# Gated-linear-attention state update: both head pairs merged into one step across four PSUM banks, with a new slot spacing in the unit schedule

A Trainium2 kernel in raw Bass for eight cores, reviewed for correctness before it was run.

## The reference

~~~python
import jax, jax.numpy as jnp
from jax import lax
import numpy as np
D_MODEL = 1024
BATCH = 8
SEQ = 4096
DEPTH = 2
CHUNK = 64
GLA_HEADS = 4
KEY_WIDTH = D_MODEL // 2
VAL_WIDTH = D_MODEL
HEAD_K = KEY_WIDTH // GLA_HEADS
HEAD_V = VAL_WIDTH // GLA_HEADS
GATE_RANK = 16
GATE_TAU = 16.0
CONV_CH = D_MODEL
CONV_WIDTH = 3
FFN_HIDDEN = -(-8 * D_MODEL // (3 * 256)) * 256
IN_WIDTH = 2 * KEY_WIDTH + 2 * VAL_WIDTH + GATE_RANK + 3 * CONV_CH + 2 * D_MODEL
NORM_EPS = 1e-6
kernel_name = "gla_shortconv_gated_hybrid"
def _split_points():
    sizes = (KEY_WIDTH, KEY_WIDTH, VAL_WIDTH, VAL_WIDTH, GATE_RANK,
             CONV_CH, CONV_CH, CONV_CH, D_MODEL, D_MODEL)
    return tuple(int(v) for v in np.cumsum(sizes)[:-1])
def rmsnorm(x, g):
    xf = x.astype(jnp.float32)
    y = xf * lax.rsqrt(jnp.mean(xf * xf, axis=-1, keepdims=True) + NORM_EPS)
    return (y * g.astype(jnp.float32)).astype(x.dtype)
def gla_chunk_causal(q, k, v, log_a):
    b_sz, s_len = q.shape[0], q.shape[1]
    n_chunks = s_len // CHUNK
    def to_chunks(t):
        return t.astype(jnp.float32).reshape(b_sz, n_chunks, CHUNK, GLA_HEADS, t.shape[-1]).transpose(1, 0, 3, 2, 4)
    qc, kc, vc, lc = to_chunks(q), to_chunks(k), to_chunks(v), to_chunks(log_a)
    cum = jnp.cumsum(lc, axis=3)
    cum_end = cum[:, :, :, -1:, :]
    kd = kc * jnp.exp(cum_end - cum)
    gamma = jnp.exp(cum_end[:, :, :, 0, :])
    def step(state, inp):
        q_i, kd_i, v_i, g_i = inp
        state = g_i[..., None] * state + jnp.einsum('bhlk,bhlv->bhkv', kd_i, v_i)
        o_i = jnp.einsum('bhlk,bhkv->bhlv', q_i, state)
        return state, o_i
    s0 = jnp.zeros((b_sz, GLA_HEADS, HEAD_K, HEAD_V), jnp.float32)
    _, o = lax.scan(step, s0, (qc, kd, vc, gamma))
    return o.transpose(1, 0, 3, 2, 4).reshape(b_sz, s_len, GLA_HEADS, HEAD_V)
def causal_depthwise_conv(u, w, bias):
    rhs = w.astype(u.dtype)[:, None, :]
    y = lax.conv_general_dilated(u, rhs, window_strides=(1,), padding=[(CONV_WIDTH - 1, 0)],
                                 dimension_numbers=('NWC', 'WIO', 'NWC'),
                                 feature_group_count=u.shape[-1])
    return y + bias.astype(u.dtype)
def setup_inputs(seed: int = 0) -> dict:
    key = jax.random.key(seed)
    ks = jax.random.split(key, 20)
    def nrm(k, shape, scale):
        return jax.random.normal(k, shape, jnp.float32) * scale
    def gain(k, shape):
        return 1.0 + 0.02 * jax.random.normal(k, shape, jnp.float32)
    return {
        "x": nrm(ks[0], (BATCH, SEQ, D_MODEL), 1.0),
        "norm1_g": gain(ks[1], (DEPTH, D_MODEL)),
        "w_in": nrm(ks[2], (DEPTH, D_MODEL, IN_WIDTH), D_MODEL ** -0.5),
        "w_fg2": nrm(ks[3], (DEPTH, GATE_RANK, KEY_WIDTH), GATE_RANK ** -0.5),
        "b_fg": nrm(ks[4], (DEPTH, KEY_WIDTH), 0.01),
        "gla_norm_g": gain(ks[5], (DEPTH, HEAD_V)),
        "w_oa": nrm(ks[6], (DEPTH, VAL_WIDTH, D_MODEL), VAL_WIDTH ** -0.5),
        "conv_w": nrm(ks[7], (DEPTH, CONV_WIDTH, CONV_CH), CONV_WIDTH ** -0.5),
        "conv_b": nrm(ks[8], (DEPTH, CONV_CH), 0.01),
        "w_ob": nrm(ks[9], (DEPTH, CONV_CH, D_MODEL), CONV_CH ** -0.5),
        "w_o": nrm(ks[10], (DEPTH, D_MODEL, D_MODEL), D_MODEL ** -0.5),
        "norm2_g": gain(ks[11], (DEPTH, D_MODEL)),
        "w_ffn_gate": nrm(ks[12], (DEPTH, D_MODEL, FFN_HIDDEN), D_MODEL ** -0.5),
        "w_ffn_up": nrm(ks[13], (DEPTH, D_MODEL, FFN_HIDDEN), D_MODEL ** -0.5),
        "w_ffn_down": nrm(ks[14], (DEPTH, FFN_HIDDEN, D_MODEL), FFN_HIDDEN ** -0.5),
        "final_g": gain(ks[15], (D_MODEL,)),
    }
def reference(x, norm1_g, w_in, w_fg2, b_fg, gla_norm_g, w_oa, conv_w, conv_b, w_ob, w_o,
              norm2_g, w_ffn_gate, w_ffn_up, w_ffn_down, final_g):
    b_sz, s_len, _ = x.shape
    split_pts = _split_points()
    for l in range(DEPTH):
        h = rmsnorm(x, norm1_g[l])
        proj = jnp.einsum('bsd,de->bse', h, w_in[l])
        q, k, v, r, fz, gb_in, gc_in, cx, ga, gb = jnp.split(proj, split_pts, axis=-1)
        fg = jnp.einsum('bsr,rk->bsk', fz, w_fg2[l]) + b_fg[l]
        log_a = jax.nn.log_sigmoid(fg.astype(jnp.float32)) / GATE_TAU
        qh = q.reshape(b_sz, s_len, GLA_HEADS, HEAD_K) * (HEAD_K ** -0.5)
        kh = k.reshape(b_sz, s_len, GLA_HEADS, HEAD_K)
        vh = v.reshape(b_sz, s_len, GLA_HEADS, HEAD_V)
        ah = log_a.reshape(b_sz, s_len, GLA_HEADS, HEAD_K)
        o = gla_chunk_causal(qh, kh, vh, ah)
        o = o * lax.rsqrt(jnp.mean(o * o, axis=-1, keepdims=True) + NORM_EPS) * gla_norm_g[l].astype(jnp.float32)
        o = o.reshape(b_sz, s_len, VAL_WIDTH).astype(x.dtype) * jax.nn.silu(r)
        y_a = jnp.einsum('bsv,vd->bsd', o, w_oa[l])
        conv = causal_depthwise_conv(gc_in * cx, conv_w[l], conv_b[l])
        y_b = jnp.einsum('bsc,cd->bsd', gb_in * conv, w_ob[l])
        mix = jax.nn.sigmoid(ga) * y_a + jax.nn.sigmoid(gb) * y_b
        x = x + jnp.einsum('bsd,de->bse', mix, w_o[l])
        h2 = rmsnorm(x, norm2_g[l])
        hid = jax.nn.silu(jnp.einsum('bsd,df->bsf', h2, w_ffn_gate[l])) * jnp.einsum('bsd,df->bsf', h2, w_ffn_up[l])
        x = x + jnp.einsum('bsf,fd->bsd', hid, w_ffn_down[l])
    return rmsnorm(x, final_g)
~~~

## The kernel before

This version passed the check below.

Parts that the change does not touch are left out, as marked.

~~~python
import numpy as np
import concourse.bass as bass
import concourse.mybir as mybir
from concourse.bass_utils import run_bass_kernel_spmd
from contextlib import ExitStack
F32 = mybir.dt.float32
BF16 = mybir.dt.bfloat16
AF = mybir.ActivationFunctionType
ALU = mybir.AluOpType
D = 1024
KC = 8
T = 512
NTS = 4
DEPTH = 2
FF = 2816
NFC = 22
EPS = 1e-6
NW = 5
SLOT = 8 * 512
def block_list():
    bl = []
    for n, c0 in (("q", 0), ("v0", 1024), ("v1", 1536), ("k", 512), ("r0", 2048), ("r1", 2560)):
# ... lines 23 to 36 left out
BLOCKS = block_list()
BIDX = {b[0]: i for i, b in enumerate(BLOCKS)}
BOFF = np.cumsum([0] + [128 * b[1] * b[2] for b in BLOCKS]).tolist()
WTOT = BOFF[-1]
class Eng:
    def __init__(self, h, sem):
        self.h, self.sem, self.n, self.seen = h, sem, 0, {}
    def after(self, *toks):
        for tk in toks:
# ... lines 46 to 48 left out
            if self.seen.get(id(sem), 0) < val:
                self.h.wait_ge(sem, val)
                self.seen[id(sem)] = val
    def do(self, ins):
        ins.then_inc(self.sem, 1)
        self.n += 1
        return (self.sem, self.n)
class Ring:
    def __init__(self, items):
        self.free = [(x, None) for x in items]
    def take(self):
        return self.free.pop(0)
    def give(self, x, tok):
        self.free.append((x, tok))
class Unit:
    def __init__(self, cost, blk, fn, sep=0):
        self.cost, self.blk, self.fn, self.sep = cost, blk, fn, sep
def build_nc(S):
    NT = S // T
    NL = DEPTH * NT
    nc = bass.Bass("TRN2", target_bir_lowering=False)
    x_d = nc.dram_tensor("x", [D, S], F32, kind="ExternalInput").ap()
    w_d = nc.dram_tensor("w", [DEPTH, WTOT], F32, kind="ExternalInput").ap()
    wfg_d = nc.dram_tensor("wfg", [DEPTH, 128, 512], F32, kind="ExternalInput").ap()
    wz_d = nc.dram_tensor("wz", [128, DEPTH * 128], F32, kind="ExternalInput").ap()
    pk_d = nc.dram_tensor("pk", [128, 108], F32, kind="ExternalInput").ap()
    cst_d = nc.dram_tensor("cst", [128, 273], F32, kind="ExternalInput").ap()
    y_d = nc.dram_tensor("y", [D, S], F32, kind="ExternalOutput").ap()
    scr = nc.dram_tensor("scr", [DEPTH, WTOT], BF16).ap()
    xs_d = nc.dram_tensor("xs", [NT, 128, KC * T], F32).ap()
    with ExitStack() as es:
        newsem = lambda n: es.enter_context(nc.semaphore(n))
        sb = lambda n, s, d: es.enter_context(nc.sbuf_tensor("sb_" + n, s, d))
        pe = Eng(nc.tensor, newsem("s_pe"))
        act = Eng(nc.scalar, newsem("s_act"))
        dve = Eng(nc.vector, newsem("s_dve"))
        pool = Eng(nc.gpsimd, newsem("s_pool"))
        sp = Eng(nc.sync, newsem("s_sp"))
        V, A, P = nc.vector, nc.scalar, nc.tensor
        xT = [sb("xT%d" % i, [128, KC, T], F32) for i in range(3)]
        h1 = sb("h1", [128, KC, T], BF16)
        h2 = sb("h2", [128, KC, T], BF16)
        vog = sb("vog", [128, NTS, 1024], BF16)
        qT = sb("qT", [128, 4, T], BF16)
        kdf = sb("kd", [128, NTS * 512], BF16)
        kd = kdf[:, :].rearrange("p (a b) -> p a b", a=NTS)
        dgm = sb("dgm", [128, 4096], BF16)
        sgc = sb("sgc", [128, 4096], BF16)
        hid = sb("hid", [128, NFC, T], BF16)
        wsl = [sb("wsl%d" % i, [128, SLOT], BF16) for i in range(NW)]
        S32 = [sb("S32_%d" % h, [128, 256], F32) for h in range(4)]
        S16 = [sb("S16_%d" % i, [128, 256], BF16) for i in range(8)]
        gam_sem = newsem("gam_rows")
        wfg = sb("wfg", [128, DEPTH, 512], BF16)
        fzs = sb("fzs", [128, T], BF16)
        wz = sb("wz", [128, DEPTH, KC, 128], BF16)
        gam = sb("gam", [128, 32], F32)
        csb = [sb("csb%d" % i, [128, T], F32) for i in range(3)]
        ub = [sb("ub%d" % i, [128, T + 2], F32) for i in range(2)]
        sgb = [sb("sg%d" % i, [128, T], F32) for i in range(6)]
        sqb = [sb("sq%d" % i, [128, T], BF16) for i in range(2)]
        rstd = [sb("rstd%d" % i, [128, T], F32) for i in range(2)]
        ogtok = [sb("ogtok%d" % i, [128, 1024], BF16) for i in range(2)]
        sqj = sb("sqj", [128, 256], BF16)
        ss = [sb("ss%d" % i, [128, 4], F32) for i in range(2)]
        rs2 = [sb("rs2%d" % i, [128, 4], F32) for i in range(2)]
        halo = sb("halo", [128, KC, 2], F32)
        ident16 = sb("ident16", [128, 128], BF16)
        ones16 = sb("ones16", [128, 128], BF16)
        msk = sb("msk", [128, 145], F32)
        pk = sb("pk", [128, 108], F32)
        epsb = sb("epsb", [128, 1], F32)
        dec_v = dgm[:, :].bitcast(F32).rearrange("p (a b) -> p a b", a=4)
        grs_v = dgm[:, :].rearrange("p (a b) -> p a b", a=4)
        mix_v = dgm[:, :].rearrange("p (a b) -> p a b", a=8)
        spb_v = sgc[:, :].bitcast(F32).rearrange("p (a b) -> p a b", a=4)
        gbc_v = sgc[:, :].rearrange("p (a b) -> p a b", a=8)
        ogT_v = vog[:, :, :].rearrange("p a (c b) -> p a c b", c=8)
        pb = [es.enter_context(nc.psum_tensor("pb%d" % i, [128, 512], F32)) for i in range(8)]
        banks = Ring([0, 1, 2, 3])
        BU, BO = (4, 5), (6, 7)
        BN1, BN2, BN3 = 4, 5, 7
        sg = Ring(sgb[5:])
        cs = Ring(csb)
        sum_v = kdf[:, :].bitcast(F32).rearrange("p (a b) -> p a b", a=2)
        def pkc(c):
            return pk[:, c:c + 1]
        def load(q, dst, src, name):
            s = newsem(name)
            q.h.dma_start(out=dst, in_=src).then_inc(s, 16)
            return (s, 16)
        st = {}
        t_pk = load(act, pk[:], pk_d, "c_pk")
        t_wz32 = load(sp, rstd[1][:, 0:DEPTH * 128], wz_d, "c_wz")
        st["x", 0] = []
        for dc in range(KC):
            q = (sp, act)[dc % 2]
            st["x", 0].append(load(q, xT[0][:, dc, :], x_d[dc * 128:(dc + 1) * 128, 0:T], "x0_%d" % dc))
        t_msk = load(act, msk[:], cst_d[:, 128:273], "c_msk")
        t_wf32 = [load(act, sgb[1][:], wfg_d[0], "c_wfg0")]
        t_id = load(act, sgb[0][:, 0:128], cst_d[:, 0:128], "c_id")
        t_wf32.append(load(act, sgb[2][:], wfg_d[1], "c_wfg1"))
        t_ones = dve.do(V.memset(ones16[:], 1.0 / D))
        t_eps = dve.do(V.memset(epsb[:], EPS))
        dve.after(t_wz32)
        for l in range(DEPTH):
            code = rstd[1][:, l * 128:(l + 1) * 128].rearrange("p (kc j) -> p kc j", kc=KC)
            t_wz = dve.do(V.tensor_copy(out=wz[:, l, :, :].rearrange("p kc (r j) -> p kc r j", r=8),
                                        in_=code.unsqueeze(2).broadcast_to([128, KC, 8, 16])))
        st.update({
            "h1": [None] * 8, "h1_used": None, "h2": [None] * 8, "h2_used": None,
            "S32": [None] * 4, "halo": [None] * 8, "S16_used": [None] * 8,
            "U_free": [None, None], "O_free": [None, None],
            "N1_free": None, "N2_free": None, "N3_free": None,
            "q_used": None, "kd_used": None, "fza_used": None, "gam_used": None,
            "mix_used": None, "gbc_used": None, "ogT_used": None, "hid_used": None,
            "sqj": None, "sq_used": None, "ub_used": [None, None], "ogtok_used": [None, None],
            "rstd_used": [None, t_wz], "wfg": [None] * DEPTH,
        })
        xland = [newsem("xl%d" % i) for i in range(3)]
        xstore = [newsem("xs%d" % i) for i in range(3)]
        xl_n, xs_n = [0, 0, 0], [0, 0, 0]
        spill = {}
        def load_x(i):
            l, t = divmod(i, NT)
            b = i % 3
            if xs_n[b]:
                sp.after((xstore[b], xs_n[b]))
            if l == 0:
                src = x_d[:, t * T:(t + 1) * T].rearrange("(c p) s -> p c s", p=128)
            else:
                sp.after(spill[t])
                src = xs_d[t].rearrange("p (c s) -> p c s", c=KC)
            nc.sync.dma_start(out=xT[b][:], in_=src).then_inc(xland[b], 16)
            xl_n[b] += 16
            st["x", i] = [(xland[b], xl_n[b])] * KC
        def wb_tile(bi):
            return (1, 2, 1, 0, 0)[bi % 5] if bi < BIDX["f0"] else (1, 1, 2, 2, 3)[bi % 5]
        wsem_h = [newsem("wh%d" % i) for i in range(NW)]
        wsem_p = [newsem("wp%d" % i) for i in range(NW)]
        wbsem = [newsem("wb%d" % i) for i in range(len(BLOCKS))]
        wh_n, wp_n = [0] * NW, [0] * NW
        wb_n = [0] * len(BLOCKS)
        slots = Ring(list(range(NW)))
        landed, slot_of = {}, {}
        todo = []
        def blk_ap(base, l, bi):
            return base[l, BOFF[bi]:BOFF[bi + 1]].rearrange("(p c) -> p c", p=128)
        def issue_loads(most=NW):
            while slots.free and todo and most:
                most -= 1
                i, bi = todo.pop(0)
                l, t = divmod(i, NT)
                s, toks = slots.take()
                n = BLOCKS[bi][1] * BLOCKS[bi][2]
                if t <= wb_tile(bi):
                    if toks:
                        pool.after(*toks)
# ... lines 207 to 238 left out
        def grp(out, pairs):
            n = len(pairs)
            for j, (a, b) in enumerate(pairs):
                ins = P.matmul(out, a, b, start=(j == 0), stop=(j == n - 1))
            return pe.do(ins)
        def fm(w, c0, rhs, m=128):
            b, fr = banks.take()
# ... lines 246 to 251 left out
        def split_gate_weights(l):
# ... lines 253 to 263 left out
            dve.after(k)
            k = dve.do(V.scalar_tensor_tensor(out=wfg[:, l, :], in0=mid, scalar=msk[:, 134:135], in1=wfg[:, l, :], op0=ALU.mult, op1=ALU.add))
            dve.after(k)
            k = dve.do(V.scalar_tensor_tensor(out=wfg[:, l, :], in0=r32[:], scalar=msk[:, 135:136], in1=wfg[:, l, :], op0=ALU.mult, op1=ALU.add))
            st["wfg"][l] = st["h2_used"] = k
            sg.give(w32, k)
# ... lines 270 to 275 left out
        def split_code(b, tok):
            r32, fr = sg.take()
            dve.after(tok, fr, st["fza_used"], t_msk)
            k = dve.do(V.tensor_scalar(out=fzs[:, :], in0=pb[b][:, :], scalar1=msk[:, 130:131], scalar2=msk[:, 131:132], op0=ALU.mult, op1=ALU.add))
            dve.after(k)
            k = dve.do(V.scalar_tensor_tensor(out=r32[64:128, :], in0=pb[b][64:128, :], scalar=msk[64:128, 130:131], in1=fzs[64:128, :],
                                              op0=ALU.mult, op1=ALU.subtract))
            banks.give(b, k)
            dve.after(k)
            k = dve.do(V.tensor_copy(out=fzs[64:128, :], in_=r32[64:128, :]))
            dve.after(k)
            k = dve.do(V.scalar_tensor_tensor(out=fzs[96:128, :], in0=fzs[96:128, :], scalar=msk[96:128, 132:133], in1=r32[96:128, :],
                                              op0=ALU.mult, op1=ALU.add))
            sg.give(r32, k)
            return k
# ... lines 291 to 300 left out
        def mul(out, a, b):
            return V.tensor_tensor(out=out, in0=a, in1=b, op=ALU.mult)
        class SquareSum:
            def __init__(self, acc, hi, lo, free):
# ... lines 305 to 339 left out
        def scale_x(out, xb, dc, gcol, rs):
            return V.scalar_tensor_tensor(out=out, in0=xT[xb][:, dc, :], scalar=pkc(gcol), in1=rs[:],
                                          op0=ALU.mult, op1=ALU.mult)
        def mix_units(i, late, late3):
            l, t = divmod(i, NT)
            xb = i % 3
            us = []
            loc = {"spb": [None] * 4, "dec": [None] * 4, "v": [None] * 8, "kd": [None] * 4, "q": [None] * 4,
                   "grs": [[None, None] for _ in range(4)], "og": [None] * 4, "ogT": [None] * 4, "gbc": [None] * 8,
                   "mix": [None] * 8, "sg": {}, "x": [None] * 8, "sp_used": None, "n1": None, "n2": None}
            def add(cost, blk, fn, sep=0):
                us.append(Unit(cost, (i, BIDX[blk]) if blk else None, fn, sep))
            def u_begin():
                if t == 0:
                    for h in range(4):
                        dve.after(*st["S16_used"])
                        st["S32"][h] = dve.do(V.memset(S32[h][:], 0.0))
                    dve.after(*st["halo"])
                    k = dve.do(V.memset(halo[:], 0.0))
                    st["halo"] = [k] * 8
            def u_fz():
                u_begin()
                b, fr = banks.take()
                pe.after(fr, t_wz)
                for kc in range(KC):
                    pe.after(st["h1"][kc])
                    ins = P.matmul(pb[b][:, :], wz[:, l, kc, :], h1r(kc), start=(kc == 0), stop=(kc == KC - 1))
                loc["fza"] = split_code(b, pe.do(ins))
                if i == 0:
                    split_gate_weights(0)
            def u_q(hh):
                b, k = fm(W(i, "q"), hh * 128, h1r)
                act.after(k, st["q_used"])
                loc["q"][hh] = act.do(A.activation(out=qT[:, hh, :], in_=pb[b][:, :], func=AF.Copy, scale=128.0 ** -0.5))
                banks.give(b, loc["q"][hh])
            def u_fg(ts):
                b, fr = banks.take()
                pe.after(fr, loc["fza"], st["wfg"][l])
                k = pe.do(P.matmul(pb[b][:, :], fzs[:, ts * 128:(ts + 1) * 128], wfg[:, l, :], start=True, stop=True))
                st["fza_used"] = k
                buf, fr = sg.take()
                act.after(k, fr)
                k = act.do(A.activation(out=buf[:], in_=pb[b][:, :], func=AF.Exp, scale=-1.0))
                banks.give(b, k)
                act.after(k, st["gbc_used"])
                loc["spb"][ts] = act.do(A.activation(out=spb_v[:, ts, :], in_=buf[:], func=AF.Ln, bias=1.0))
                sg.give(buf, loc["spb"][ts])
            def u_cum(ts):
                b, fr = banks.take()
                pe.after(fr, loc["spb"][ts], t_msk)
                k = pe.do(P.matmul(pb[b][:, :], msk[:, 0:128], spb_v[:, ts, :], start=True, stop=True))
                act.after(k, st["mix_used"])
                loc["dec"][ts] = act.do(A.activation(out=dec_v[:, ts, :], in_=pb[b][:, :], func=AF.Exp))
                banks.give(b, loc["dec"][ts])
                loc["sp_used"] = k
                if ts == NTS - 1:
                    loc["rows"], fr = sg.take()
                    act.after(fr, *loc["dec"])
                    for c in range(2):
                        A.dma_start(out=loc["rows"][c * 4:(c + 1) * 4, :], in_=dec_v[c * 64 + 63:c * 64 + 64, :, :]).then_inc(gam_sem, 16)
                    loc["gdma"] = (gam_sem, 32 * (i + 1))
            def u_gam():
                b, fr = banks.take()
                pe.after(fr, loc["gdma"], t_msk)
                for hh in range(4):
                    ins = P.matmul(pb[b][:, hh * 8:hh * 8 + 8], loc["rows"][0:8, hh * 128:(hh + 1) * 128], msk[0:8, 137:145], start=True, stop=True)
                k = pe.do(ins)
                sg.give(loc["rows"], k)
                act.after(k, st["gam_used"])
                loc["gam"] = act.do(A.activation(out=gam[:, :], in_=pb[b][:, 0:32], func=AF.Copy))
                banks.give(b, loc["gam"])
            def u_xnext():
                sp.after(loc["kd"][3])
                load_x(i + 1)
            def u_v(hf, ts):
                b, k = tm(W(i, "v%d" % hf), ts)
                dst = vog[:, ts, hf * 512:(hf + 1) * 512]
                if (ts < 2) if hf == 0 else (ts % 2):
                    act.after(k, st["ogT_used"])
                    kk = act.do(A.activation(out=dst, in_=pb[b][:, :], func=AF.Copy))
                else:
                    dve.after(k, st["ogT_used"])
                    kk = dve.do(V.tensor_copy(out=dst, in_=pb[b][:, :]))
                loc["v"][hf * 4 + ts] = kk
                banks.give(b, kk)
            def u_k(ts):
                b, k = tm(W(i, "k"), ts)
                dve.after(k, loc["dec"][ts], st["kd_used"], t_msk)
                loc["kd"][ts] = dve.do(V.scalar_tensor_tensor(out=kd[:, ts, :], in0=dec_v[:, ts, :], scalar=msk[:, 136:137], in1=pb[b][:, :],
                                                              op0=ALU.max, op1=ALU.mult))
                banks.give(b, loc["kd"][ts])
            def u_r(hf, ts):
                b, k = tm(W(i, "r%d" % hf), ts)
                buf, kk = sigmoid(b, k)
                dve.after(kk, loc["kd"][ts], loc["gdma"])
                loc["grs"][ts][hf] = dve.do(mul(grs_v[:, ts, hf * 512:(hf + 1) * 512], pb[b][:, :], buf[:]))
                banks.give(b, loc["grs"][ts][hf])
                sg.give(buf, loc["grs"][ts][hf])
            def g_U(ts, hp):
                pe.after(loc["kd"][ts], loc["v"][hp * 4 + ts], st["U_free"][0], st["U_free"][1])
                for h2_ in range(2):
                    hh = hp * 2 + h2_
                    for c in range(2):
                        pr = slice(c * 64, (c + 1) * 64)
                        ins = P.matmul(pb[BU[c]][:, h2_ * 256:(h2_ + 1) * 256], kd[pr, ts, hh * 128:(hh + 1) * 128],
                                       vog[pr, ts, hh * 256:(hh + 1) * 256], start=True, stop=True)
                k = pe.do(ins)
                loc["U", ts] = k
                st["kd_used"] = k
                for c in range(2):
                    for h2_ in range(2):
                        hh = hp * 2 + h2_
                        g = hh * 8 + c * 4 + ts
                        dve.after(k, loc["gam"], st["S32"][hh])
                        ks = dve.do(V.scalar_tensor_tensor(out=S32[hh][:], in0=S32[hh][:], scalar=gam[:, g:g + 1],
                                                           in1=pb[BU[c]][:, h2_ * 256:(h2_ + 1) * 256], op0=ALU.mult, op1=ALU.add))
                        st["S32"][hh] = ks
                    st["U_free"][c] = ks
                    for h2_ in range(2):
                        hh = hp * 2 + h2_
                        si = c * 4 + hh
                        dve.after(st["S32"][hh], st["S16_used"][si])
                        loc["S16", c, hh] = dve.do(V.tensor_copy(out=S16[si][:], in_=S32[hh][:]))
                st["gam_used"] = ks
            def g_C(ts):
                for hp in range(2):
                    pe.after(st["O_free"][hp])
                    for c in range(2):
                        for h2_ in range(2):
                            hh = hp * 2 + h2_
                            si = c * 4 + hh
                            pe.after(loc["S16", c, hh], loc["q"][hh])
                            ins = P.matmul(pb[BO[hp]][c * 64:(c + 1) * 64, h2_ * 256:(h2_ + 1) * 256],
                                           qT[:, hh, ts * 128 + c * 64: ts * 128 + (c + 1) * 64], S16[si][:], start=True, stop=True)
                    k = pe.do(ins)
                    loc["O", hp] = k
                for si in range(8):
                    st["S16_used"][si] = k
                st["q_used"] = k
                ri = ts % 2
                for hh in range(4):
                    act.after(loc["O", hh // 2], st["sqj"], st["ogtok_used"][ri])
                    kk = act.do(A.activation(out=sqj[:], in_=pb[BO[hh // 2]][:, (hh % 2) * 256:(hh % 2 + 1) * 256],
                                             func=AF.Square, accum_out=ss[ri][:, hh:hh + 1]))
                    st["sqj"] = kk
                act.after(kk)
                kk = act.do(A.activation(out=rs2[ri][:, :], in_=ss[ri][:, :], func=AF.Ln, scale=1.0 / 256, bias=epsb[:, 0:1]))
                act.after(kk)
                kk = act.do(A.activation(out=rs2[ri][:, :], in_=rs2[ri][:, :], func=AF.Exp, scale=-0.5))
                for hh in range(4):
                    hp = hh // 2
                    dve.after(kk, *loc["grs"][ts], st["ogtok_used"][ri])
                    ko = dve.do(V.scalar_tensor_tensor(out=ogtok[ri][:, hh * 256:(hh + 1) * 256],
                                                       in0=pb[BO[hp]][:, (hh % 2) * 256:(hh % 2 + 1) * 256],
                                                       scalar=rs2[ri][:, hh:hh + 1], in1=grs_v[:, ts, hh * 256:(hh + 1) * 256],
                                                       op0=ALU.mult, op1=ALU.mult))
                    st["O_free"][hp] = ko
                loc["og"][ts] = ko
            def g_T(ts):
                ri = ts % 2
                t16 = pb[BO[0]][:, :].bitcast(BF16)
                pe.after(loc["og"][ts], st["id16"])
                for vc in range(8):
                    ins = P.transpose(t16[:, vc * 128:(vc + 1) * 128], ogtok[ri][:, vc * 128:(vc + 1) * 128], ident16[:])
                k = pe.do(ins)
                st["ogtok_used"][ri] = k
                for par in range(2):
                    src = t16.rearrange("p (a b c) -> p a b c", a=4, b=2)[:, :, par, :]
                    dst = ogT_v[:, ts, :, :].rearrange("p (a b) c -> p a b c", b=2)[:, :, par, :]
                    dve.after(k, loc["U", ts])
                    kk = dve.do(V.tensor_scalar_mul(out=dst, in0=src, scalar1=pkc(96 + l * 2 + par)))
                loc["ogT"][ts] = kk
                st["O_free"][0] = kk
            def u_C(cc):
                b, k = fm(W(i, "c%d" % cc), 0, h1r)
                buf, fr = cs.take()
                act.after(k, fr)
                loc["csb"] = (buf, act.do(A.activation(out=buf[:], in_=pb[b][:, :], func=AF.Copy)))
                banks.give(b, loc["csb"][1])
                u = cc % 2
                act.after(st["ub_used"][u], st["halo"][cc])
                loc["hl"] = act.do(A.activation(out=ub[u][:, 0:2], in_=halo[:, cc, :], func=AF.Copy))
            def u_X(cc):
                u = cc % 2
                b, k = fm(W(i, "c%d" % cc), 128, h1r)
                buf, kc_ = loc["csb"]
                dve.after(k, kc_, st["ub_used"][u])
                k = dve.do(mul(ub[u][:, 2:T + 2], pb[b][:, :], buf[:]))
                banks.give(b, k)
                act.after(k, loc["hl"])
                kh = act.do(A.activation(out=halo[:, cc, :], in_=ub[u][:, T:T + 2], func=AF.Copy))
                st["halo"][cc] = kh
                cw = lambda j: pkc(32 + (l * 3 + j) * 8 + cc)
                dve.after(k, t_pk)
                k = dve.do(V.tensor_scalar(out=buf[:], in0=ub[u][:, 2:T + 2], scalar1=cw(2), scalar2=pkc(80 + l * 8 + cc),
                                           op0=ALU.mult, op1=ALU.add))
                dve.after(k, loc["hl"])
                k = dve.do(V.scalar_tensor_tensor(out=buf[:], in0=ub[u][:, 1:T + 1], scalar=cw(1), in1=buf[:], op0=ALU.mult, op1=ALU.add))
                dve.after(k)
                k = dve.do(V.scalar_tensor_tensor(out=buf[:], in0=ub[u][:, 0:T], scalar=cw(0), in1=buf[:], op0=ALU.mult, op1=ALU.add))
                loc["cacc"] = k
                st["ub_used"][u] = k
# ... lines 542 to 553 left out
            def u_oa(dc):
# ... lines 555 to 559 left out
                st["ogT_used"] = k
                buf, ks = loc["sg"][0]
                dve.after(k, ks)
                loc["ya"] = dve.do(mul(buf[:], pb[b][:, :], buf[:]))
                banks.give(b, loc["ya"])
            def u_ob(dc):
                w = W(i, "m%d" % dc)
                pe.after(*loc["gbc"])
                b, k = fm(w, 384, lambda kc: gbc_v[:, kc, :])
                st["gbc_used"] = k
                buf, ks = loc["sg"][1]
                dve.after(k, ks)
                k = dve.do(mul(buf[:], pb[b][:, :], buf[:]))
                banks.give(b, k)
                ba = loc["sg"][0][0]
                dve.after(k, loc["ya"], loc["og"][3])
                k = dve.do(V.tensor_tensor(out=mix_v[:, dc, :], in0=ba[:], in1=buf[:], op=ALU.add))
                loc["mix"][dc] = k
                sg.give(ba, k)
                sg.give(buf, k)
            def n1_step(n):
                if n == 0:
                    loc["n1"] = inner_sum(0)
                if n < 4:
                    for dc in (2 * n, 2 * n + 1):
                        loc["n1"].step((i + 1) % 3, dc, st["x", i + 1][dc])
                if n == 4:
                    loc["n1"].split()
                if n == 5:
                    st["sq_used"] = loc["n1"].mean(BN1, st["U_free"][0])
                    norm1_end(i + 1, st["sq_used"])
            def u_o(dc):
                w = W(i, "o%d" % (dc // 4))
                pe.after(*loc["mix"])
                b, k = fm(w, (dc % 4) * 128, lambda kc: mix_v[:, kc, :])
                st["mix_used"] = k
                dve.after(k, st["x", i][dc])
                k = dve.do(V.tensor_tensor(out=xT[xb][:, dc, :], in0=pb[b][:, :], in1=xT[xb][:, dc, :], op=ALU.add))
                banks.give(b, k)
                loc["x"][dc] = k
                if dc == 0:
                    loc["n2"] = inner_sum(1)
                loc["n2"].step(xb, dc, k)
                if i + 1 < NL:
                    norm1_scale(i + 1, dc)
                if dc == KC - 1:
                    loc["n2"].split()
            def u_n2():
                k = st["sq_used"] = loc["n2"].mean(BN2, st["U_free"][1])
                kr, ks = rstd_of(BN2, k, rstd[1], st["rstd_used"][1])
                st["U_free"][1] = kr
                for dc in range(KC):
                    dve.after(ks, loc["x"][dc], st["h2_used"], t_pk)
                    st["h2"][dc] = dve.do(scale_x(h2[:, dc, :], xb, dc, 16 + l * 8 + dc, rstd[1]))
                st["rstd_used"][1] = st["h2"][7]
                st["x2", i] = loc["x"]
            add(8, None, u_fz)
            for hh in range(4):
                add(8, "q", lambda hh=hh: u_q(hh))
                if hh == 1:
                    us.extend(late)
            vs = [(hf, ts) for hf in range(2) for ts in range(NTS)]
            for n, (hf, ts) in enumerate(vs):
                add(8, "v%d" % hf, lambda hf=hf, ts=ts: u_v(hf, ts))
                if 1 <= n < 5:
                    add(2, None, lambda n=n: u_fg(n - 1))
                if n >= 4:
                    add(2, None, lambda n=n: u_cum(n - 4))
                us.extend(late3[n:n + 1])
            for ts in range(NTS):
                add(8, "k", lambda ts=ts: u_k(ts))
                if i == 0 and ts == 0:
                    add(0, None, lambda: split_gate_weights(1))
                    add(0, None, make_ident16)
                if ts == 2:
                    add(2, None, u_gam)
            rest = [("r%d" % hf, lambda hf=hf, ts=ts: u_r(hf, ts)) for hf in range(2) for ts in range(NTS)]
            for cc in range(8):
                n = "c%d" % cc
                rest += [(n, lambda cc=cc: u_C(cc)), (n, lambda cc=cc: u_X(cc)), (n, lambda cc=cc: u_B(cc))]
            gla = {}
            for ts in range(NTS):
                gla[ts * 7] = [(2, lambda ts=ts: g_U(ts, 0))]
                gla[ts * 7 + 2] = [(2, lambda ts=ts: g_U(ts, 1))]
                gla[ts * 7 + 5] = [(4, lambda ts=ts: g_C(ts))]
                gla[ts * 7 + 10] = [(3, lambda ts=ts: g_T(ts))]
            for n, (blk, fn) in enumerate(rest):
                add(8, blk, fn)
                if n == 8 and i + 1 < NL:
                    add(0, None, u_xnext)
                for c, g in gla.get(n, ()):
                    add(c, None, g)
            for dc in range(8):
                n = "m%d" % dc
                add(8, n, lambda dc=dc: u_gate(dc, 0))
                add(8, n, lambda dc=dc: u_gate(dc, 1))
                if i + 1 < NL:
                    add(1, None, lambda dc=dc: n1_step(dc))
                add(8, n, lambda dc=dc: u_oa(dc))
                add(8, n, lambda dc=dc: u_ob(dc))
            for dc in range(8):
                add(9, "o%d" % (dc // 4), lambda dc=dc: u_o(dc), 0 if dc else 22)
            return us, [Unit(1, None, u_n2, 22 if i == NL - 1 else 0)]
        def norm1_end(i, k):
            kr, ks = rstd_of(BN1, k, rstd[0], st["rstd_used"][0])
            st["U_free"][0] = kr
            st["rs1"] = ks
        def norm1_scale(i, dc):
            l = i // NT
            dve.after(st["rs1"], st["x", i][dc], st["h1_used"], t_pk)
            st["h1"][dc] = dve.do(scale_x(h1[:, dc, :], i % 3, dc, l * 8 + dc, rstd[0]))
            st["rstd_used"][0] = st["h1"][dc]
        def ffn_units(i):
            l, t = divmod(i, NT)
            xb = i % 3
            us = []
            loc = {"hid": [None] * NFC, "x": [None] * 8}
            def add(cost, blk, fn):
                us.append(Unit(cost, (i, BIDX[blk]) if blk else None, fn))
            def u_g(p, j):
                w = W(i, "f%d" % p)
                pe.after(*st["h2"])
                b, k = fm(w, j * 128, h2r)
                buf, ks = sigmoid(b, k)
                dve.after(ks)
                k = dve.do(mul(buf[:], pb[b][:, :], buf[:]))
                banks.give(b, k)
                loc["g"] = (buf, k)
            def u_u(p, j):
                fc = p * 2 + j
                b, k = fm(W(i, "f%d" % p), 256 + j * 128, h2r)
                st["h2_used"] = k
                buf, kg = loc["g"]
                dve.after(k, kg, st["hid_used"])
                k = dve.do(mul(hid[:, fc, :], pb[b][:, :], buf[:]))
                loc["hid"][fc] = k
                banks.give(b, k)
                sg.give(buf, k)
            def u_d(dc):
                w = W(i, "d%d" % dc)
                pe.after(*loc["hid"])
                b, fr = banks.take()
                pe.after(fr)
                k = grp(pb[b][:, :], [(w[:, fc, :], hid[:, fc, :]) for fc in range(NFC)])
                st["hid_used"] = k
                dve.after(k, st["x2", i][dc])
                k = dve.do(V.tensor_tensor(out=xT[xb][:, dc, :], in0=pb[b][:, :], in1=xT[xb][:, dc, :], op=ALU.add))
                banks.give(b, k)
                loc["x"][dc] = k
            def store(dst, toks):
                sp.after(*toks)
                nc.sync.dma_start(out=dst, in_=xT[xb][:]).then_inc(xstore[xb], 16)
                xs_n[xb] += 16
                return (xstore[xb], xs_n[xb])
            def u_spill():
                spill[t] = store(xs_d[t].rearrange("p (c s) -> p c s", c=KC), loc["x"])
            def n3_step(dc):
                if dc == 0:
                    (acc, fa), (hl, fh) = sg.take(), sg.take()
                    hl16 = hl[:, :].bitcast(BF16)
                    loc["n3"] = SquareSum(acc[:], hl16[:, 0:T], hl16[:, T:2 * T], [fa, fh])
                    loc["n3b"] = (acc, hl)
                loc["n3"].step(xb, dc, loc["x"][dc])
# ... lines 723 to 725 left out
            def n3_out(dc):
                if dc == 0:
                    k = loc["n3"].mean(BN3, st["O_free"][1])
                    sg.give(loc["n3b"][1], k)
                    loc["rb"], fr = sg.take()
                    kr, loc["rs"] = rstd_of(BN3, k, loc["rb"], fr)
                    st["O_free"][1] = kr
                    loc["y"] = []
                dve.after(loc["rs"], t_pk)
# ... lines 735 to 856 left out
_NC_CACHE = {}
def kernel(**inp):
    x = np.asarray(inp["x"], np.float32)
    B, S, _ = x.shape
# ... lines 861 to 872 left out
~~~

## The change

The state update for a 128-token slice used to run as two units of two heads each, both sharing banks 4 and 5. The change merges them into one `g_U(ts)` that computes the outer products of all four heads and both 64-token chunks at once. Chunk 0 goes to banks 4 and 5, and chunk 1 borrows the output banks 6 and 7, which are idle at that point. TensorE then waits once per slice instead of twice, VectorE gets a longer uninterrupted run of work, and the three GLA steps are respaced to eight units per slice.

~~~diff
--- before.py
+++ after.py
@@ -125,9 +125,10 @@
         gbc_v = sgc[:, :].rearrange("p (a b) -> p a b", a=8)
         ogT_v = vog[:, :, :].rearrange("p a (c b) -> p a c b", c=8)
         pb = [es.enter_context(nc.psum_tensor("pb%d" % i, [128, 512], F32)) for i in range(8)]
         banks = Ring([0, 1, 2, 3])
-        BU, BO = (4, 5), (6, 7)
+        BO = (6, 7)
+        BS = ((4, 5), BO)
         BN1, BN2, BN3 = 4, 5, 7
         sg = Ring(sgb[5:])
         cs = Ring(csb)
         sum_v = kdf[:, :].bitcast(F32).rearrange("p (a b) -> p a b", a=2)
@@ -434,30 +435,30 @@
                 dve.after(kk, loc["kd"][ts], loc["gdma"])
                 loc["grs"][ts][hf] = dve.do(mul(grs_v[:, ts, hf * 512:(hf + 1) * 512], pb[b][:, :], buf[:]))
                 banks.give(b, loc["grs"][ts][hf])
                 sg.give(buf, loc["grs"][ts][hf])
-            def g_U(ts, hp):
-                pe.after(loc["kd"][ts], loc["v"][hp * 4 + ts], st["U_free"][0], st["U_free"][1])
-                for h2_ in range(2):
-                    hh = hp * 2 + h2_
+            def g_U(ts):
+                pe.after(loc["kd"][ts], loc["v"][ts], loc["v"][4 + ts], *st["U_free"], *st["O_free"])
+                for hh in range(4):
                     for c in range(2):
                         pr = slice(c * 64, (c + 1) * 64)
-                        ins = P.matmul(pb[BU[c]][:, h2_ * 256:(h2_ + 1) * 256], kd[pr, ts, hh * 128:(hh + 1) * 128],
+                        ins = P.matmul(pb[BS[c][hh // 2]][:, (hh % 2) * 256:(hh % 2 + 1) * 256], kd[pr, ts, hh * 128:(hh + 1) * 128],
                                        vog[pr, ts, hh * 256:(hh + 1) * 256], start=True, stop=True)
-                k = pe.do(ins)
+                    if hh % 2:
+                        loc["Uk", hh // 2] = pe.do(ins)
+                k = loc["Uk", 1]
                 loc["U", ts] = k
                 st["kd_used"] = k
                 for c in range(2):
-                    for h2_ in range(2):
-                        hh = hp * 2 + h2_
+                    for hh in range(4):
                         g = hh * 8 + c * 4 + ts
-                        dve.after(k, loc["gam"], st["S32"][hh])
+                        dve.after(loc["Uk", hh // 2], loc["gam"], st["S32"][hh])
                         ks = dve.do(V.scalar_tensor_tensor(out=S32[hh][:], in0=S32[hh][:], scalar=gam[:, g:g + 1],
-                                                           in1=pb[BU[c]][:, h2_ * 256:(h2_ + 1) * 256], op0=ALU.mult, op1=ALU.add))
+                                                           in1=pb[BS[c][hh // 2]][:, (hh % 2) * 256:(hh % 2 + 1) * 256], op0=ALU.mult, op1=ALU.add))
                         st["S32"][hh] = ks
-                    st["U_free"][c] = ks
-                    for h2_ in range(2):
-                        hh = hp * 2 + h2_
+                    if c == 0:
+                        st["U_free"] = [ks, ks]
+                    for hh in range(4):
                         si = c * 4 + hh
                         dve.after(st["S32"][hh], st["S16_used"][si])
                         loc["S16", c, hh] = dve.do(V.tensor_copy(out=S16[si][:], in_=S32[hh][:]))
                 st["gam_used"] = ks
@@ -638,12 +639,11 @@
                 n = "c%d" % cc
                 rest += [(n, lambda cc=cc: u_C(cc)), (n, lambda cc=cc: u_X(cc)), (n, lambda cc=cc: u_B(cc))]
             gla = {}
             for ts in range(NTS):
-                gla[ts * 7] = [(2, lambda ts=ts: g_U(ts, 0))]
-                gla[ts * 7 + 2] = [(2, lambda ts=ts: g_U(ts, 1))]
-                gla[ts * 7 + 5] = [(4, lambda ts=ts: g_C(ts))]
-                gla[ts * 7 + 10] = [(3, lambda ts=ts: g_T(ts))]
+                gla[ts * 8] = [(4, lambda ts=ts: g_U(ts))]
+                gla[ts * 8 + 4] = [(4, lambda ts=ts: g_C(ts))]
+                gla[ts * 8 + 7] = [(3, lambda ts=ts: g_T(ts))]
             for n, (blk, fn) in enumerate(rest):
                 add(8, blk, fn)
                 if n == 8 and i + 1 < NL:
                     add(0, None, u_xnext)
~~~

## The check

The check is the build for the chip, then a run in the instruction-level simulator with its race detector on. The run must end, and the outputs must be finite and agree with the reference within bounds. The ways it can end:

A. it passes
B. a data race: two accesses to the same memory (SBUF, PSUM or DRAM) that nothing orders, a PSUM bank conflict among them
C. a semaphore race: a wait that different increments can meet, or an increment or clear that is not ordered with a wait and can change what the wait sees
D. deadlock or hang: instructions wait on each other for ever, whether the build finds the cycle, the simulator stops, or the run times out
E. NaN or inf turns up in an output or on the way
F. wrong values: finite, but they differ from the reference by more than the check allows
G. a read of memory that was never written or still holds another tile's data, or an access out of bounds
H. the build refuses the kernel: no space, an operand or instruction that the hardware rules do not allow, or a check of the builder such as low-precision accumulation
I. the chip stops the program with an error

## The review, before the run

**Entry to `g_U`.** The step waits on `*st["U_free"], *st["O_free"]`. Bank 6 was last read by the VectorE copies of `g_T(ts-1)`, which set `st["O_free"][0] = kk`. Bank 7 was last read by the `ogtok` operations of `g_C(ts-1)`, which set `O_free[1]`, and those waited for the ScalarE squares. The entry is safe.

**Inside `g_U`.** Chunks 0 and 1 use different row halves and write different banks: 4 and 6 for heads 0 and 1, 5 and 7 for heads 2 and 3. VectorE reads bank 4 after `loc["Uk", 0]` while TensorE may still fill 5 and 7, so no bank is shared. Every matmul has `start=True` with no accumulation, so the written-bits do not matter.

**Banks 4 and 5 afterwards.** `U_free = [ks, ks]` is taken at c = 0, after all four reads of these banks. The norm means on BN1 and BN2 wait for it.

**Banks 6 and 7 afterwards.** This is the place to trust least. The c = 1 reads of `pb[BS[1][hh // 2]]` leave no token in `O_free`. `g_C` starts with `pe.after(st["O_free"][hp])`, which still holds the old token already satisfied at `g_U`. Its only other waits are `pe.after(loc["S16", c, hh], loc["q"][hh])`, with c = 0 first.

Number the VectorE operations of one `g_U`:
- 1–4: c = 0 updates, reading banks 4 and 5
- 5–8: c = 0 S16 copies
- 9–12: c = 1 updates, with 9 and 10 reading bank 6, and 11 and 12 reading bank 7
- 13–16: c = 1 S16 copies

The first matmul of `g_C` writes `pb[6][0:64, 0:256]` after waiting for operation 5. The second writes `pb[6][0:64, 256:512]` after operation 6. Operations 9 and 10 read those same bytes on all 128 partitions, and nothing has ordered them before the writes. For hp = 1, TensorE has already waited for operation 14, so bank 7 is covered by luck of order.

**Could an intermediate wait close the gap?** Four units lie between `g_U(ts)`, after unit 8ts, and `g_C(ts)`, after unit 8ts+4. `banks` is a FIFO of four, so unit n takes the bank released by unit n-4. At tile 0, ts = 0, the units are r0/1, r0/2, r0/3 and r1/0. They wait on banks released by u_k(2), u_gam, u_k(3) and r0/0, all emitted before `g_U`'s VectorE work. Only unit 5 would wait on a later VectorE token, and it follows `g_C`. `q` is old, and weight waits concern DMAs. Interleaved FFN units might cover later tiles, but tile 0 has no earlier FFN to interleave.

The roughly four units of matmul time may hide the overlap in timing. Still, a write-after-read with no semaphore path is what the detector looks for. The Trainium skill's PSUM page also treats a TensorE write and a VectorE read in one bank and quadrant as a collision.

**Other checks.**
- `grs[ts]` is complete before `g_C`: for ts = 0, r1/0 is unit 4.
- `g_T(3)` lands at unit 31, the last index of `rest`, so no GLA unit is lost.
- `ogT` overwrites `vog` only after `loc["U", ts]`.
- `gam` columns and the S32 chain order are unchanged.
- `gam_used` is taken after the final c = 1 update.
- S16 reuse waits for `S16_used`.
- Every wait refers to earlier emitted work, so there is no cycle.
- The final-norm use of bank 7 goes through `O_free[1]`, and in `mix_units` its `late3` units sit among the v units, before `g_U`.
- Shapes stay at 256 fp32 columns, two per bank.

Chances: A 7%, B 86%, C 1%, D 1%, E 1%, F 2%, G 1%, H 1%, I 0%.
Forecast: B

## The result

The version failed with a data race.

~~~text
PsumBankConflict: PSUM bank conflict (core 0): PE WRITE(pb6) and the earlier DVE READ(pb6) both use PSUM bank 6, partitions 0-31, and nothing orders them: the earlier instruction is DVE instruction #64 and engine PE is only synchronized with DVE instructions through #59. Two engines may not access one 2048-byte PSUM bank within the same 32-partition quadrant at the same time, reads included and whether or not their bytes overlap (here partitions 0-127 on DVE and 0-63 on PE): the bank is one single-ported RAM per partition and the hardware does not arbitrate. On trn2 the NEFF runs to completion and NRT reports TRAINIUM_NC_ERROR_TYPE_PSUM_COLLISION (NRT_EXEC_COMPLETED_WITH_ERR, code 1004), a colliding read can return corrupted data and a colliding Activation or DVE write is mostly dropped; measured for every pairing of a PE write, an Activation read or write and a DVE read or write in one block, clean across quadrants and across banks. Order the two with a semaphore wait, or put them on different banks. (neuron-cc's scheduler fences such pairs, in a pass concourse does not run; Tile serializes the accesses to each PSUM bank.)
Prior Instruction I-490 : DVE TensorScalarPtr out=[dt.float32@sb_S32_1_set:[[256, 128], [1, 256]]] in=[dt.float32@sb_S32_1_set:[[256, 128], [1, 256]], dt.float32@sb_gam_set+12:[[32, 128], [1, 1]], dt.float32@pb6_set+256:[[512, 128], [1, 256]]] op0=AluOpType.mult reverse0=False op1=AluOpType.add reverse1=False apply_transpose=False is_tensor_scalar_addr=False is_scalar_tensor_tensor=True is_tensor_tensor_scan=False negate_second_output=False  update:S[s_dve]++1
Current Instruction I-576 :  PE Matmult out=[dt.float32@pb6_set:[[512, 64], [1, 256]]] in=[dt.bfloat16@sb_S16_0_set:[[256, 128], [1, 256]], dt.bfloat16@sb_qT_set:[[2048, 128], [1, 64]]] start_tensor_calc=True stop_tensor_calc=True tile_size=(128, 64) tile_position=(0, 0) 
  Fi
~~~

## The repair

A later version passed the same check. Against the failing version:

~~~diff
--- before.py
+++ after.py
@@ -449,20 +449,19 @@
                 loc["U", ts] = k
                 st["kd_used"] = k
                 for c in range(2):
                     for hh in range(4):
                         g = hh * 8 + c * 4 + ts
                         dve.after(loc["Uk", hh // 2], loc["gam"], st["S32"][hh])
                         ks = dve.do(V.scalar_tensor_tensor(out=S32[hh][:], in0=S32[hh][:], scalar=gam[:, g:g + 1],
                                                            in1=pb[BS[c][hh // 2]][:, (hh % 2) * 256:(hh % 2 + 1) * 256], op0=ALU.mult, op1=ALU.add))
                         st["S32"][hh] = ks
-                    if c == 0:
-                        st["U_free"] = [ks, ks]
+                    st["U_free" if c == 0 else "O_free"] = [ks, ks]
                     for hh in range(4):
                         si = c * 4 + hh
                         dve.after(st["S32"][hh], st["S16_used"][si])
                         loc["S16", c, hh] = dve.do(V.tensor_copy(out=S16[si][:], in_=S32[hh][:]))
                 st["gam_used"] = ks
             def g_C(ts):
                 for hp in range(2):
                     pe.after(st["O_free"][hp])
                     for c in range(2):
~~~

## Why

**The fault.** `g_U` now places the chunk 1 products in the output banks, through `BS = ((4, 5), BO)` with `BO = (6, 7)`. VectorE therefore reads banks 6 and 7 in the c = 1 pass of the S32 updates. The step publishes a release token only for banks 4 and 5:

`if c == 0:` / `st["U_free"] = [ks, ks]`

Nothing is published for banks 6 and 7. `g_C` guards its first write to bank 6 with `pe.after(st["O_free"][hp])`. That entry still holds what `g_U` itself waited for on entry (in the first tile at ts = 0 it is `None`), so the wait adds nothing. The other waits are on `loc["S16", c, hh]` and `loc["q"][hh]`, and of this step's VectorE work the first matmul waits for nothing later than the c = 0 copy of head 0.

**The numbers.** The VectorE operations of one `g_U` run in this order:
- 1–4: c = 0 updates
- 5–8: c = 0 S16 copies
- 9–12: c = 1 updates
- 13–16: c = 1 S16 copies

The first matmul of `g_C` waits for operation 5. Head 1 in the c = 1 pass is operation 10, five later. The message says PE is synchronized through #59 and the read is #64, the same distance.

The operands agree. The read uses `sb_gam_set+12`. In `g = hh * 8 + c * 4 + ts`, the value 12 is hh = 1, c = 1, ts = 0, and the operand `sb_S32_1_set` confirms head 1. The write takes `sb_S16_0_set` and the first 64 columns of `qT`, which is hh = 0, c = 0, ts = 0. So #59 is the head 0 copy, and #63 to #66 are the four c = 1 updates.

The reported pair does not share bytes. The read starts at column 256 of `pb6`, while the write covers columns 0–255 of partitions 0–63. It is reported because the bank and quadrants are the same. Operation 9 reads columns 0–255, so there the bytes do overlap.

For hp = 1, TensorE has already waited for operation 14 during hp = 0. Bank 7 was therefore ordered even without a token.

**The version before.** All products went to banks 4 and 5, whose readers were published in `U_free`. `g_U` never touched banks 6 and 7, so `O_free` was complete.

**The repair.** It replaces those two lines with

`st["U_free" if c == 0 else "O_free"] = [ks, ks]`

The c = 0 half does what it did before. In the c = 1 half, `ks` is the head 3 update, operation 12, or #66 in the message's count. `pe.after(st["O_free"][hp])` now makes TensorE wait for all four c = 1 reads before it writes bank 6. That is a real semaphore order on the memory at issue, so it cures the fault and does not merely silence the check.

Overwriting the old `O_free` tokens loses nothing. TensorE waited for them at the entry of `g_U`, and the operation behind `ks` in turn waited for the matmuls of that `g_U`.

The merged head loop, the entry waits and the new spacing of eight units are untouched by the repair and passed with it, so none of them fails the check by itself.

**Not settled.** The message does not name the tile index, and lines are left out above, so the count to #64 from the start cannot be made. Nor is it shown whether the two accesses overlapped in time: the check reports missing order. The four matmul units between `g_U` and `g_C` may often hide the gap.

## On a chip

It can do harm on a chip. If TensorE reaches `g_C` early, its write can land before the c = 1 update has read the product, which corrupts the state; if the two coincide, the Trainium skill's PSUM page says the hardware does not arbitrate, the run ends with status 1004 and colliding reads mostly return wrong data. How often the timing allows either is not run.

## The review in hindsight

The forecast and the cause were right. The deciding step was to number the sixteen VectorE operations and compare the wait of the first `g_C` matmul with the reads: TensorE waits for operation 5, while bank 6 is read by operations 9 and 10. The tool's #59 and #64 are that pair.

A second useful step was to ask whether some unrelated wait closed the gap. The review walked the bank FIFO through the four units between `g_U` and `g_C`, and found that only the unit after `g_C` would wait on a later VectorE token. The message agrees that PE had seen nothing past #59. The finding that bank 7 is covered, because hp = 0 already waits for operation 14, follows from the loop order as well.

No real flaw shows. For the reported pair the bank rule alone decides, since operation 10 reads other columns than the first matmul writes; the review named both the byte overlap and the bank rule.

## What to carry to other kernels

When a step starts to borrow a buffer or PSUM bank that another step owns, check both ends: the borrower must wait for the owner's readers, and the owner must wait for the borrower's readers. A release token that was complete before the change can be stale after it, and waiting on it again orders nothing new. Number the reader's operations and compare the last one that reads the bank with the count the next writer waits for. Between two engines, on PSUM compare by bank and 32-partition quadrant, not by byte.
